# A change to a kernel

A Trainium2 kernel in Tile. Each change is traced through the code before it is run; then its result is given, and at the end why.

## The inputs

From the reference program:

~~~python
D_MODEL = 1024
BATCH = 1
SEQ = 512
DEPTH = 4
N_MIXERS = 3
EXPAND = 2
D_INNER = EXPAND * D_MODEL
POOL_WINDOWS = (2, 4, 8, 16)
N_POOL_GROUPS = len(POOL_WINDOWS)
POOL_GROUP = D_INNER // N_POOL_GROUPS
CONV_WIDTH = 3
N_HEADS = 16
QK_NOPE_DIM = 128
QK_ROPE_DIM = 64
V_HEAD_DIM = D_INNER // N_HEADS
Q_LORA_RANK = 384
KV_LORA_RANK = 256
MLA_IN_DIM = Q_LORA_RANK + KV_LORA_RANK + QK_ROPE_DIM + D_INNER
ATTN_SCALE = (QK_NOPE_DIM + QK_ROPE_DIM) ** -0.5
ROPE_BASE = 10000.0
Q_BLOCK = 128
NORM_EPS = 1e-6
MAX_POS_OFFSET = 1024
N_POOL = (DEPTH + 2) // 3
N_CONV = (DEPTH + 1) // 3
N_MLA = DEPTH // 3
kernel_name = "hybrid_pool_conv_mla_gated_trunk"
_drawn_inputs = setup_inputs
def setup_inputs(seed: int = 0) -> dict:
    key = jax.random.key(seed)
    ks = jax.random.split(key, 20)
    def normal(k, shape, scale):
        return jax.random.normal(k, shape, jnp.float32) * scale
    def gain(k, shape):
        return 1.0 + 0.02 * jax.random.normal(k, shape, jnp.float32)
    x = normal(ks[0], (BATCH, SEQ, D_MODEL), 1.0)
    offset = jax.random.randint(ks[1], (BATCH, 1), 0, MAX_POS_OFFSET, dtype=jnp.int32)
    positions = (offset + jnp.arange(SEQ, dtype=jnp.int32)[None, :]).astype(jnp.int32)
    return {
        "x": x,
        "positions": positions,
        "pool_norm": gain(ks[2], (N_POOL, D_MODEL)),
        "pool_w_in": normal(ks[3], (N_POOL, D_MODEL, 2 * D_INNER), D_MODEL ** -0.5),
        "pool_w_grp": normal(ks[4], (N_POOL, N_POOL_GROUPS, POOL_GROUP, POOL_GROUP), POOL_GROUP ** -0.5),
        "pool_scale": gain(ks[5], (N_POOL, D_INNER)),
        "pool_w_out": normal(ks[6], (N_POOL, D_INNER, D_MODEL), D_INNER ** -0.5),
        "conv_norm": gain(ks[7], (N_CONV, D_MODEL)),
        "conv_w_in": normal(ks[8], (N_CONV, D_MODEL, 4 * D_INNER), D_MODEL ** -0.5),
        "conv_w": normal(ks[9], (N_CONV, CONV_WIDTH, D_INNER), CONV_WIDTH ** -0.5),
        "conv_w_out": normal(ks[10], (N_CONV, D_INNER, D_MODEL), D_INNER ** -0.5),
        "mla_norm": gain(ks[11], (N_MLA, D_MODEL)),
        "mla_w_in": normal(ks[12], (N_MLA, D_MODEL, MLA_IN_DIM), D_MODEL ** -0.5),
        "mla_q_norm": gain(ks[13], (N_MLA, Q_LORA_RANK)),
        "mla_w_q_up": normal(ks[14], (N_MLA, Q_LORA_RANK, N_HEADS * (QK_NOPE_DIM + QK_ROPE_DIM)), Q_LORA_RANK ** -0.5),
        "mla_kv_norm": gain(ks[15], (N_MLA, KV_LORA_RANK)),
        "mla_w_kv_up": normal(ks[16], (N_MLA, KV_LORA_RANK, N_HEADS * (QK_NOPE_DIM + V_HEAD_DIM)), KV_LORA_RANK ** -0.5),
        "mla_w_out": normal(ks[17], (N_MLA, D_INNER, D_MODEL), D_INNER ** -0.5),
        "final_norm": gain(ks[18], (D_MODEL,)),
    }
def setup_inputs(seed=0):
    import zlib
    import numpy as np
    out = dict(_drawn_inputs(seed))
    spreads = {}
    factors = {'pool_scale': 3.72,
     'conv_norm': 2.807,
     'mla_norm': 8.0,
     'mla_q_norm': 8.0,
     'mla_kv_norm': 8.0,
     'final_norm': 2.901}
    for name, (base, spread) in spreads.items():
        noise = np.random.default_rng([zlib.crc32(name.encode()), seed]).standard_normal(out[name].shape)
        drawn = base * np.exp(spread * noise) if base else spread * noise
        out[name] = __import__('jax').numpy.asarray(drawn.astype(out[name].dtype))
    for name, factor in factors.items():
        out[name] = (out[name] * factor).astype(out[name].dtype)
    return out
~~~

## The kernel

This version passes the check below. Parts that the changes do not touch are left out, as marked.

~~~python
from contextlib import ExitStack
import numpy as np
import concourse.bass as bass
import concourse.tile as tile
from concourse import mybir
from concourse._compat import with_exitstack
F32 = mybir.dt.float32
F32R = mybir.dt.float32r
I32 = mybir.dt.int32
AF = mybir.ActivationFunctionType
ALU = mybir.AluOpType
PSUM = bass.MemoryType.PSUM
P = 128
S = 512
D = 1024
DI = 2048
KD = D // P
KI = DI // P
NT = S // P
H = 16
DN = 128
DR = 64
QL = 384
KVL = 256
EPS = 1e-6
SCALE = float((DN + DR) ** -0.5)
WINDOWS = (2, 4, 8, 16)
# ... lines 28 to 34 stand in the diff
PC = {}
_n = 0
for _name, _w in (
    ("pool_norm0", 8), ("pool_norm1", 8), ("conv_norm", 8), ("mla_norm", 8),
    ("q_norm", 3), ("kv_norm", 2), ("pool_scale0", 16), ("pool_scale1", 16),
# ... lines 40 to 42 left out
    _n += _w
NPAR = _n
C_ID, C_MASK, C_INV, C_FREQ, C_SIGN, NCON = 0, 128, 640, 704, 705, 706
@with_exitstack
# ... lines 47 to 55 stand in the diff
    def nm(s):
        cnt[0] += 1
# ... lines 58 to 71 stand in the diff
    nc.scalar.activation(act0, act0, AF.Silu)
    ident = con[:, C_ID : C_ID + P]
    maskw = con[:, C_MASK : C_MASK + S]
    ones = cp.tile([P, P], F32R, name="ones")
# ... lines 76 to 101 stand in the diff
        nc.tensor.matmul(pwarm, dummy[:, :P], dummy, start=True, stop=True)
    def pcol(name, i):
        return par[:, PC[name][0] + i : PC[name][0] + i + 1]
    def split(src, s, eng="act", w=S):
        h, l = ut(s + "h", F32R, w), ut(s + "l", F32R, w)
        if eng == "act":
            nc.scalar.activation(h, src, AF.Copy)
        else:
# ... lines 110 to 127 stand in the diff
        nc.tensor.matmul(out, ah, bl, start=False, stop=False)
        nc.tensor.matmul(out, al, bh, start=False, stop=last)
    def mtile(out, wh, wl, xs, k0=0, kn=KD, ktot=KD, stride=P, off=0):
        for k in range(kn):
            c = slice(k * stride + off, k * stride + off + P)
            mm3(out, wh[:, c], wl[:, c], *xs[k0 + k], first=(k0 + k == 0), last=(k0 + k == ktot - 1))
    class Stats:
        def __init__(self, dim, n):
            self.dim, self.n, self.i, self.sum = dim, n, 0, None
        def add(self, t):
            sq = ut("sq")
            nc.scalar.activation(sq, t, AF.Square)
            if self.sum is None:
                self.sum = sq
            else:
                eng = nc.vector if self.i == self.n - 1 else nc.gpsimd
                eng.tensor_tensor(out=self.sum, in0=self.sum, in1=sq, op=ALU.add)
            self.i += 1
            if self.i == self.n:
                self.parts = split(self.sum, "ss")
        def rows(self):
            st = ps("st")
            for t in self.parts:
# ... lines 151 to 157 stand in the diff
                )
            r = sp.tile([P, NT], F32, tag="sr", name=nm("sr"))
            nc.gpsimd.tensor_tensor(out=r, in0=v, in1=mhalf, op=ALU.pow)
            return r
        def start(self):
            r = self.rows()
            rh = sp.tile([P, NT], F32R, tag="rh", name=nm("rh"))
            nc.vector.tensor_copy(rh, r)
            nc.vector.tensor_tensor(out=r, in0=r, in1=f(rh), op=ALU.subtract)
            self.dg = []
            for t in (f(rh), r):
                dg = ut("dg", F32R)
                for i in range(NT):
                    nc.vector.tensor_scalar_mul(dg[:, i * P : (i + 1) * P], ident, t[:, i : i + 1])
                self.dg.append(dg)
        def bcast(self):
            pr = ps("pr")
            nc.tensor.matmul(pr, ones, self.dg[0], start=True, stop=False)
            nc.tensor.matmul(pr, ones, self.dg[1], start=False, stop=True)
            R = ut("R")
            nc.scalar.activation(R, pr, AF.Copy)
# ... lines 179 to 242 stand in the diff
                    lo = 2 * d - 1
                    nc.gpsimd.tensor_tensor(out=nx[:, lo:], in0=cur[:, lo:], in1=cur[:, lo - d : S + PAD - d], op=ALU.add)
                    cur, d = nx, 2 * d
                pd = ut("pd")
                nc.vector.scalar_tensor_tensor(out=pd, in0=cur[:, PAD:], scalar=1.0 / w, in1=u[:, PAD:], op0=ALU.mult, op1=ALU.subtract)
                hd = sp.tile([P, PAD], F32, tag="hd", name=nm("hd"))
# ... lines 249 to 259 stand in the diff
                    for e in range(2):
# ... lines 261 to 318 stand in the diff
        ang, n0, nh, t = ut("ang"), ut("n0"), ut("nh"), ut("t")
        sin, cos = cp.tile([P, S], F32, name="sin"), cp.tile([P, S], F32, name="cos")
        ts = nc.vector.tensor_scalar
        nc.vector.tensor_copy(t, pi)
        ts(out=ang, in0=t, scalar1=con[:, C_FREQ : C_FREQ + 1], scalar2=None, op0=ALU.mult)
        mg = 1.5 * 2.0**23
        ts(out=n0, in0=ang, scalar1=float(1 / (2 * np.pi)), scalar2=mg, op0=ALU.mult, op1=ALU.add)
        ts(out=n0, in0=n0, scalar1=mg, scalar2=None, op0=ALU.subtract)
        mh = mg * 2048.0
        ts(out=nh, in0=n0, scalar1=mh, scalar2=None, op0=ALU.add)
        ts(out=nh, in0=nh, scalar1=mh, scalar2=None, op0=ALU.subtract)
        nc.vector.tensor_tensor(out=n0, in0=n0, in1=nh, op=ALU.subtract)
        c1 = 6.28125
        c2 = float(np.float32(round((2 * np.pi - c1) * 2.0**21) / 2.0**21))
        c3 = float(2 * np.pi - c1 - c2)
        r = ang
        for c in (c1, c2, c3):
            for n in (nh, n0):
                nc.vector.scalar_tensor_tensor(out=r, in0=n, scalar=-c, in1=r, op0=ALU.mult, op1=ALU.add)
        pi32 = float(np.nextafter(np.float32(np.pi), np.float32(0)))
        ts(out=r, in0=r, scalar1=pi32, scalar2=-pi32, op0=ALU.min, op1=ALU.max)
        nc.scalar.activation(sin, r, AF.Sin)
        hp = cp.tile([P, 1], F32, name="hp")
        nc.gpsimd.memset(hp, float(np.pi / 2))
        ts(out=t, in0=r, scalar1=-1.0, scalar2=None, op0=ALU.mult)
        nc.vector.tensor_tensor(out=t, in0=t, in1=r, op=ALU.max)
        nc.scalar.activation(cos, t, AF.Sin, scale=-1.0, bias=hp)
        return cos, sin
    def mla_layer(xn, cos, sin):
        win = a["mla_in"]
# ... lines 349 to 362 stand in the diff
            nc.vector.tensor_tensor(out=kr0, in0=kr0, in1=cos, op=ALU.mult)
# ... lines 364 to 374 stand in the diff
            for i, t in enumerate(tiles):
                n = ut("ln")
# ... lines 377 to 394 stand in the diff
        vs, qrs, qk, sm, tt = {}, {}, {}, {}, {}
        hold, last = {}, {}
        def values(g):
            wh, wl = wchunk(wv[g], pool=True)
            for tk in range(NT):
                pv = ps("pv")
                for k in range(2):
                    ts_ = slice(tk * P, (tk + 1) * P)
                    xh, xl = kvl[k]
                    c = slice(k * S, (k + 1) * S)
                    nc.tensor.matmul(pv, xh[:, ts_], wh[:, c], start=(k == 0), stop=False)
                    nc.tensor.matmul(pv, xh[:, ts_], wl[:, c], start=False, stop=False)
                    nc.tensor.matmul(pv, xl[:, ts_], wh[:, c], start=False, stop=(k == 1))
                vs[g, tk] = split(pv, "v")
        def qrope(g):
            wh, wl = wchunk(wq[8 + g], 768, pool=True)
            ab = []
            for e in range(2):
                pa = ps("pa")
                mtile(pa, wh, wl, ql, kn=3, ktot=3, stride=2 * P, off=e * P)
                t = ut("qr")
                nc.scalar.activation(t, pa, AF.Copy)
                ab.append(t)
            A, B = ab
            t1, t2 = ut("t1"), ut("t2")
            nc.vector.tensor_tensor(out=t1, in0=A, in1=cos, op=ALU.mult)
            nc.vector.tensor_tensor(out=t2, in0=B, in1=sin, op=ALU.mult)
            nc.vector.tensor_tensor(out=t1, in0=t1, in1=t2, op=ALU.subtract)
            nc.vector.tensor_tensor(out=t2, in0=B, in1=cos, op=ALU.mult)
# ... lines 424 to 426 left out
            order = [parts[0], parts[2], parts[1], parts[3]]
            for hh in range(4):
                st = ut("qrs", F32R)
# ... lines 430 to 443 left out
        def scores(h):
# ... lines 445 to 449 left out
            for i in range(NT - 1, -1, -1):
# ... lines 451 to 458 left out
                pt = views[i]
# ... lines 460 to 470 left out
        def turn_p(h):
            pts = sm.pop(h)
            tt[h] = []
            t0, t1, t2 = [ut("th", F32R), ut("tl", F32R)], [ut("th", F32R), ut("tl", F32R)], ut("th", F32R)
            views = [t0, [t[:, : 3 * P] for t in t1], [t2[:, : 2 * P], t2[:, 2 * P :]], [t[:, 3 * P :] for t in t1]]
            for j in range(NT):
                lo = j * P
                pj = ps("pj")
                for i in range(j, NT):
                    nc.tensor.transpose(pj[:, i * P : (i + 1) * P], pts[i][:, lo : lo + P], ident)
                th, tl = views[j]
                nc.scalar.activation(th, pj[:, lo:], AF.Copy)
                nc.vector.tensor_tensor(out=tl, in0=pj[:, lo:], in1=f(th), op=ALU.subtract)
                tt[h].append((th, tl))
        def mix(h):
            po = ps("po")
            dv = slice((h % 4) * P, (h % 4 + 1) * P)
            for j, (th, tl) in enumerate(tt.pop(h)):
                lo = j * P
                vh, vl = vs[h // 4, j]
                nc.tensor.matmul(po[:, lo:], vh[:, dv], th, start=(j == 0), stop=False)
                nc.tensor.matmul(po[:, lo:], vh[:, dv], tl, start=False, stop=False)
                nc.tensor.matmul(po[:, lo:], vl[:, dv], th, start=False, stop=(j == NT - 1))
            nc.vector.tensor_tensor(out=szs[h], in0=po, in1=szs[h], op=ALU.mult)
        ys = []
        def split_y(eng=nc.vector):
            h, l = ut("yh", F32R), ut("yl", F32R)
            t = szs[len(ys)]
            nc.scalar.activation(h, t, AF.Copy)
            eng.tensor_tensor(out=l, in0=t, in1=f(h), op=ALU.subtract)
            ys.append((h, l))
# ... lines 502 to 508 stand in the diff
                if g < 3:
                    if (e, pos) == VALUES_AT[g]:
                        values(g + 1)
                    if (e, pos) == ROTARY_AT[g]:
# ... lines 513 to 522 left out
            if h >= SPLIT_Y_FROM:
                for _ in range(2):
                    split_y(nc.gpsimd)
            if h + 1 == H:
                o0 = ps("o")
                out_half(a["mla_out"], ys, 0, 0, o0, pool=True)
            turn_p(h)
            extra(4)
        mix(H - 1)
        while len(ys) < H:
# ... lines 533 to 576 stand in the diff
    def turn(g):
        for c in range(2):
            pt = ps("xt")
            for q in range(4):
                nc.tensor.transpose(pt[:, q * P : (q + 1) * P], xt[4 * c + q][:, g * P : (g + 1) * P], ident)
# ... lines 582 to 592 stand in the diff
        nc.vector.tensor_tensor(out=t, in0=po, in1=t, op=ALU.add)
# ... lines 594 to 626 stand in the diff
        b = slice(i * P, (i + 1) * P)
# ... lines 628 to 638 stand in the diff
            nc.scalar.activation(fsq[:, c], t[:, c], AF.Square, accum_out=acc)
            nc.vector.scalar_tensor_tensor(out=v, in0=acc, scalar=1.0 / D, in1=v, op0=ALU.mult, op1=ALU.add)
        r = sp.tile([P, 1], F32, tag="fr", name=nm("fr"))
        nc.gpsimd.tensor_tensor(out=r, in0=v, in1=mhalf[:, 0:1], op=ALU.pow)
        for c in range(2):
            if c:
                nc.vector.tensor_tensor(out=t, in0=t, in1=gf[1], op=ALU.mult)
            o = ut("fo")
            if c:
                nc.scalar.activation(o, t, AF.Copy, scale=r)
            else:
                nc.vector.tensor_scalar_mul(o, xtok[i, c], r)
            (nc.scalar if c else nc.sync).dma_start(a["out"][i * P : (i + 1) * P, c * S : (c + 1) * S], o)
def _constants():
    con = np.zeros((P, NCON), np.float32)
    con[:, C_ID : C_ID + P] = np.eye(P, dtype=np.float32)
    q, k = np.arange(P)[:, None], np.arange(P)[None, :]
    con[:, C_MASK + S - P : C_MASK + S] = np.where(k <= q, 0.0, -1e30).astype(np.float32)
    t = np.arange(1, PAD + 1, dtype=np.float32)
    for g, w in enumerate(WINDOWS):
        con[:, C_INV + PAD * g : C_INV + PAD * (g + 1)] = np.float32(1.0) / np.minimum(t, np.float32(w))
    freq = (ROPE_BASE ** (-np.arange(0, DR, 2) / DR)).astype(np.float32)
    con[:, C_FREQ] = np.tile(freq, P // 32)
    con[:, C_SIGN] = np.tile(np.repeat(np.array([-1.0, 1.0], np.float32), 32), 2)
    return con
def _layout(i):
# ... lines 665 to 673 stand in the diff
        "xT": i["x"][0].T,
        "positions": i["positions"],
        "con": _constants(),
        "par": np.concatenate(
            [cols(i["pool_norm"][0]), cols(i["pool_norm"][1]), cols(i["conv_norm"][0]), cols(i["mla_norm"][0]),
# ... lines 679 to 696 stand in the diff
    out["q_up"] = np.concatenate([nope, rot], axis=0)
    kv = i["mla_w_kv_up"][0].reshape(2, P, H, 2, P)
    for n, e in (("k_up", 0), ("v_up", 1)):
        out[n] = kv[:, :, :, e].reshape(2, P, 4, S).transpose(2, 1, 0, 3).reshape(4, P, CH)
    return {k: np.ascontiguousarray(v) for k, v in out.items()}
# ... lines 702 to 708 stand in the diff
        for k, v in arrays.items()
    }
    aps["out"] = nc.dram_tensor("out", (S, D), F32, kind="ExternalOutput").ap()
    with tile.TileContext(nc, schedule_with_timeline_sim=True) as tc:
        trunk_kernel(tc, aps)
    r = _run(nc, [arrays], core_ids=[0])
    return np.asarray(r.results[0]["out"]).reshape(1, S, D)
~~~

## The check

Each version is built for the chip and then run in the instruction-level simulator with its race detector on. The run must end, and the outputs must be finite and agree with the reference within bounds. A version can fail by a data race, a semaphore race, a deadlock, NaN or inf, wrong values, a read of memory that it has not written, or a refusal by the build. The simulator fills memory that was never written with NaN and refuses most reads of bytes that still belong to an earlier tile. Tile gives a tile its slot at its first write; tiles of one tag take their slots in the order in which the code first writes them, while other ready work may be reordered; a deadlock over slots is found when the kernel is built.

## Change 1, to the kernel above

~~~diff
--- before.py
+++ after.py
@@ -28,7 +28,11 @@
 ROPE_BASE = 10000.0
 PAD = 16
 CH = 1024
+HS = S // 2
+KK = KD // 2
 WARM = 8
+NU = 72
+BUFS = {"wr": 5, "wh": 4, "ws": 2, "xg": 1}
 VALUES_AT = ((0, 3), (2, 0), (2, 0))
 ROTARY_AT = ((2, 1), (1, 1), (1, 1))
 SPLIT_Y_FROM = 10
@@ -47,9 +51,8 @@
 def trunk_kernel(ctx: ExitStack, tc: tile.TileContext, a):
     nc = tc.nc
     cp = ctx.enter_context(tc.tile_pool(name="cp", bufs=1))
-    xp = ctx.enter_context(tc.tile_pool(name="xp", bufs=1))
-    wp = ctx.enter_context(tc.tile_pool(name="wp", bufs=3))
-    up = ctx.enter_context(tc.tile_pool(name="up", bufs=67))
+    wp = ctx.enter_context(tc.tile_pool(name="wp", bufs=1))
+    up = ctx.enter_context(tc.tile_pool(name="up", bufs=NU))
     sp = ctx.enter_context(tc.tile_pool(name="sp", bufs=4))
     pp = ctx.enter_context(tc.tile_pool(name="pp", bufs=8, space=PSUM))
     cnt = [0]
@@ -58,14 +61,20 @@
         return f"{s}_{cnt[0]}"
     def ut(s, dt=F32, w=S):
         return up.tile([P, S + PAD], dt, tag="u", name=nm(s))[:, :w]
+    def wt(s, tag, dt=F32R, w=CH):
+        return wp.tile([P, CH], dt, tag=tag, name=nm(s), bufs=BUFS[tag])[:, :w]
+    def halves(t):
+        return t.rearrange("p (a b) -> p a b", b=HS)
+    def twice(t):
+        return t.unsqueeze(1).to_broadcast([P, 2, HS])
     def ps(s):
         return pp.tile([P, S], F32, tag="ps", name=nm(s))
     def f(t):
         return t.bitcast(F32)
     con = cp.tile([P, NCON], F32, name="con")
     par = cp.tile([P, NPAR], F32, name="par")
-    xt = [xp.tile([P, S], F32, name=f"x{m}") for m in range(KD)]
-    dummy = cp.tile([P, S], F32R, name="dummy")
+    xt = [ut("x") for m in range(KD)]
+    dummy = ut("dummy", F32R)
     nc.vector.memset(f(dummy), 0.0)
     act0 = cp.tile([P, 1], F32, name="act0")
     nc.gpsimd.memset(act0, 0.0)
@@ -76,26 +85,22 @@
     nc.gpsimd.memset(f(ones), 1.0)
     mhalf = cp.tile([P, NT], F32, name="mhalf")
     nc.gpsimd.memset(mhalf, -0.5)
-    raw0 = {}
+    def load_pair(src):
+        r, r4, s13 = wt("wr", "wr"), wp.tile([P, S], F32R, tag="wq", name=nm("wq"), bufs=2), wt("s13", "wr")
+        nc.sync.dma_start(f(r), src[:, :CH])
+        nc.sync.dma_start(f(r4), src[:, CH + S :])
+        for q in range(2):
+            nc.sync.dma_start(f(s13)[:, q * S : (q + 1) * S], src[:, CH : CH + S])
+        nc.gpsimd.dma_start(f(s13), src[:, :CH], accum_op=ALU.add)
+        return r, r4, s13
     def load_x(m):
         nc.sync.dma_start(xt[m], a["xT"][m * P : (m + 1) * P, :])
-    def load_w(m, hf):
-        raw0[m, hf] = ut("wr")
-        nc.sync.dma_start(raw0[m, hf], a["pool_in0"][m][:, hf * S : (hf + 1) * S])
     load_x(0)
     nc.sync.dma_start(par, a["par"])
-    load_w(0, 0)
-    load_w(1, 0)
-    for m in range(1, 4):
+    load_x(1)
+    loaded = [load_pair(a["pool_in0"][0])]
+    for m in range(2, KD):
         load_x(m)
-    load_w(0, 1)
-    load_w(1, 1)
-    for m in range(4, KD):
-        load_x(m)
-    raw2 = []
-    for m in (2, 3):
-        raw2.append(wp.tile([P, CH], F32, tag="wr", name=nm("wr")))
-        nc.sync.dma_start(raw2[-1], a["pool_in0"][m])
     nc.sync.dma_start(con, a["con"])
     pwarm = ps("warm")
     for i in range(WARM):
@@ -110,18 +115,16 @@
             nc.vector.tensor_copy(h, src)
         nc.vector.tensor_tensor(out=l, in0=src, in1=f(h), op=ALU.subtract)
         return h, l
-    def wchunk(src, width=CH, pool=False, raw=None):
-        if raw is None:
-            raw = wp.tile([P, CH], F32, tag="wr", name=nm("wr"))[:, :width]
-            nc.sync.dma_start(raw, src)
-        h = wp.tile([P, CH], F32R, tag="wh", name=nm("wh"))[:, :width]
-        l = wp.tile([P, CH], F32R, tag="wl", name=nm("wl"))[:, :width]
+    def wchunk(src, width=CH, pool=False):
+        l = wt("wr", "wr", w=width)
+        nc.sync.dma_start(f(l), src)
+        h = wt("wh", "wh", w=width)
         if pool:
-            nc.gpsimd.tensor_scalar(out=h, in0=raw, scalar1=1.0, scalar2=1.0, op0=ALU.mult, op1=ALU.mult)
-            nc.gpsimd.tensor_tensor(out=l, in0=raw, in1=f(h), op=ALU.subtract)
+            nc.gpsimd.tensor_scalar(out=h, in0=f(l), scalar1=1.0, scalar2=1.0, op0=ALU.mult, op1=ALU.mult)
+            nc.gpsimd.tensor_tensor(out=l, in0=f(l), in1=f(h), op=ALU.subtract)
         else:
-            nc.scalar.activation(h, raw, AF.Copy)
-            nc.vector.tensor_tensor(out=l, in0=raw, in1=f(h), op=ALU.subtract)
+            nc.scalar.activation(h, f(l), AF.Copy)
+            nc.vector.tensor_tensor(out=l, in0=f(l), in1=f(h), op=ALU.subtract)
         return h, l
     def mm3(out, ah, al, bh, bl, first, last):
         nc.tensor.matmul(out, ah, bh, start=first, stop=False)
@@ -151,7 +154,7 @@
                 nc.tensor.matmul(st, ones, t, start=(t is self.parts[0]), stop=(t is self.parts[1]))
             v = sp.tile([P, NT], F32, tag="sv", name=nm("sv"))
             for i in range(NT):
-                d = sp.tile([P, P], F32, tag="sd", name=nm("sd"))
+                d = sp.tile([P, P], F32, tag="sd", name=nm("sd"), bufs=2)
                 nc.vector.tensor_tensor_reduce(
                     out=d, in0=st[:, i * P : (i + 1) * P], in1=ident, scale=1.0 / self.dim, scalar=EPS,
                     op0=ALU.mult, op1=ALU.add, accum_out=v[:, i : i + 1],
@@ -179,64 +182,154 @@
             return R
     class XNorm:
         def __init__(self, gain):
-            self.gain, self.xs, self.st = gain, [], Stats(D, KD)
+            self.gain, self.fm, self.st = gain, [], Stats(D, KD)
         def add(self, m, stats=True):
-            g = pcol(self.gain, m)
-            h, l = ut("xh", F32R), ut("xl", F32R)
-            nc.scalar.activation(h, xt[m], AF.Identity, scale=g)
-            nc.vector.scalar_tensor_tensor(out=l, in0=xt[m], scalar=g, in1=f(h), op0=ALU.mult, op1=ALU.subtract)
-            self.xs.append((h, l))
+            if m % 2 == 0:
+                self.xg = wt("xg", "xg", F32)
+            nc.scalar.activation(self.xg[:, m % 2 * S : (m % 2 + 1) * S], xt[m], AF.Identity, scale=pcol(self.gain, m))
             if stats:
                 self.st.add(xt[m])
+            if m % 2:
+                self.forms(m // 2)
+        def forms(self, kk):
+            xg, F = self.xg, {}
+            if kk % 2 == 0:
+                self.b21 = ut("b21h", F32R), ut("b21l", F32R)
+            c = slice(kk % 2 * HS, (kk % 2 + 1) * HS)
+            def both(src, names):
+                h, l = ut("fh", F32R), ut("fl", F32R)
+                nc.scalar.activation(halves(h), src, AF.Copy)
+                nc.vector.tensor_tensor(out=halves(l), in0=src, in1=halves(f(h)), op=ALU.subtract)
+                for q, n in enumerate(names):
+                    F[n] = h[:, q * HS : (q + 1) * HS], l[:, q * HS : (q + 1) * HS]
+            both(xg.rearrange("p (a b) -> p a b", b=S)[:, :, HS:], ("B12", "B22"))
+            d1, d2 = ut("d1"), ut("d2")
+            nc.vector.tensor_tensor(out=halves(d1), in0=halves(xg[:, HS : 3 * HS]), in1=twice(xg[:, :HS]), op=ALU.subtract)
+            stt = nc.vector.scalar_tensor_tensor
+            stt(out=d2[:, :HS], in0=d1[:, :HS], scalar=-1.0, in1=xg[:, S : S + HS], op0=ALU.mult, op1=ALU.subtract)
+            stt(out=d2[:, HS:], in0=d2[:, :HS], scalar=-1.0, in1=xg[:, S + HS :], op0=ALU.mult, op1=ALU.subtract)
+            both(halves(d1), ("N1", "T3"))
+            both(halves(d2), ("N2", "T4"))
+            h, l = self.b21[0][:, c], self.b21[1][:, c]
+            nc.scalar.activation(h, xg[:, S : S + HS], AF.Copy)
+            nc.vector.tensor_tensor(out=l, in0=xg[:, S : S + HS], in1=f(h), op=ALU.subtract)
+            F["B21"] = h, l
+            self.fm.append(F)
+    def weights(src, loaded=None):
+        r, r4, s13 = loaded or load_pair(src)
+        def high(t, h):
+            nc.scalar.activation(h, f(t), AF.Copy)
+            return h
+        def low(t, h):
+            nc.vector.tensor_tensor(out=t, in0=f(t), in1=f(h), op=ALU.subtract)
+            return h, t
+        ha, hc, hs = high(r, wt("ah", "wh")), high(r4, ut("ch", F32R)), high(s13, wt("sh", "wh"))
+        s24 = wt("s24", "ws")
+        nc.vector.tensor_tensor(out=f(s24)[:, :S], in0=f(s13)[:, :S], in1=f(r)[:, S:], op=ALU.add)
+        nc.vector.tensor_tensor(out=f(s24)[:, S:], in0=f(s24)[:, :S], in1=f(r4), op=ALU.add)
+        ht = high(s24, wt("th", "ws"))
+        A, A12, S13, S24 = low(r, ha), low(r4, hc), low(s13, hs), low(s24, ht)
+        def part(hl, q):
+            return [t[:, q * S : (q + 1) * S] for t in hl]
+        return {"A22": part(A, 0), "A11": part(A, 1), "A12": A12, "S1": part(S13, 0), "S3": part(S13, 1),
+                "S2": part(S24, 0), "S4": part(S24, 1)}
+    def product(pair, w, xf, what, form, out, begin=False, end=False, after=None):
+        wh, wl = w[what]
+        one = None
+        for kk in range(KK):
+            c = slice(kk * P, (kk + 1) * P)
+            xh, xl = xf[kk][form]
+            i = nc.tensor.matmul(out, wh[:, c], xh, start=begin and kk == 0, stop=False, skip_group_check=True)
+            if one is None:
+                one = i.ins
+                if after is not None:
+                    tc.add_manual_dep(one, after.name, mybir.DependencyInfo(mybir.DependencyClass.NoSync, mybir.DependencyReason.DATA), reason="flags")
+            nc.tensor.matmul(out, wh[:, c], xl, start=False, stop=False, skip_group_check=True)
+            nc.tensor.matmul(out, wl[:, c], xh, start=False, stop=end and kk == KK - 1, skip_group_check=True)
+        return one
+    def seven(w, xf):
+        bx, bv = ps("bx"), ps("bv")
+        X, Y, V, Z = bx[:, :HS], bx[:, HS:], bv[:, HS * 0 : HS], bv[:, HS:]
+        ue, ee = ut("ue"), ut("ee")
+        def snap(dst, src):
+            nc.scalar.activation(dst, src, AF.Copy)
+        first = product(0, w, xf, "A11", "B12", X, begin=True)
+        second = product(0, w, xf, "A12", "B22", Z, begin=True)
+        snap(ue[:, HS:], X)
+        product(0, w, xf, "A22", "T4", Y, after=first)
+        product(0, w, xf, "S1", "N1", V, after=second)
+        snap(ee[:, HS:], Y)
+        product(0, w, xf, "S2", "N2", X)
+        snap(ee[:, :HS], V)
+        product(0, w, xf, "S4", "B21", V, end=True)
+        snap(ue[:, :HS], X)
+        product(0, w, xf, "S3", "T3", X, end=True)
+        E, O = ut("E"), ut("O")
+        nc.vector.tensor_tensor(out=E, in0=bv, in1=ue, op=ALU.add)
+        nc.vector.tensor_tensor(out=halves(O), in0=twice(X), in1=halves(ee), op=ALU.add)
+        return E, O
     class Layer:
-        def __init__(self, xn, at=(1, 3)):
+        def __init__(self, xn, at=(1, 2)):
             self.xn, self.R, self.n, self.posts, self.at = xn, None, 0, [], at
-        def tile(self, src, what, post, pt=None, raw=None):
-            if pt is None:
-                wh, wl = wchunk(src, raw=raw)
-                pt = ps(what)
-                mtile(pt, wh, wl, self.xn.xs)
+        def pair(self, src, post, loaded=None):
+            E, O = seven(weights(src, loaded), self.xn.fm)
             self.n += 1
             if self.n == self.at[0]:
                 self.xn.st.start()
-            self.posts.append((post, pt))
+            self.posts.append((post, E, O))
             if self.n == self.at[1]:
                 self.R = self.xn.st.bcast()
+                self.Rn = ut("Rn")
+                nc.scalar.mul(self.Rn, self.R, -1.0)
             if self.R is not None:
-                for fn, t in self.posts:
-                    fn(t)
+                for fn, *t in self.posts:
+                    fn(*t)
                 self.posts = []
-    def out_half(w, ys, m, hf, o, pool=False, after=()):
+    def out_half(w, ys, m, hf, o, pool=False, after=(), alone=False):
         with ExitStack() as es:
             for i in after:
                 es.enter_context(tc.issue_after(i))
             wh, wl = wchunk(w[m, hf], pool=pool)
-        mtile(o, wh, wl, ys, k0=8 * hf, kn=8, ktot=KI)
-    def out_proj(w, ys, gain, o0=None, after=()):
+        if alone:
+            mtile(o, wh, wl, ys, kn=8, ktot=8)
+        else:
+            mtile(o, wh, wl, ys, k0=8 * hf, kn=8, ktot=KI)
+    def split_all(ys):
+        for i, y in enumerate(ys):
+            ys[i] = split(y, "y")
+    def out_part(w, ys, hf, xn=None):
+        split_all(ys)
+        for m in range(KD):
+            o = ps("o")
+            out_half(w, ys, m, hf, o, alone=True)
+            nc.vector.tensor_tensor(out=xt[m], in0=o, in1=xt[m], op=ALU.add)
+            if xn is not None:
+                xn.add(m)
+    def out_proj(w, ys, gain, o0, after=()):
         xn = XNorm(gain)
         for m in range(KD):
-            if m == 0 and o0 is not None:
+            if m == 0:
                 o = o0
             else:
                 o = ps("o")
                 out_half(w, ys, m, 0, o, after=after if m < 2 else ())
-            out_half(w, ys, m, 1, o, pool=m == 0 and o0 is not None)
+            out_half(w, ys, m, 1, o, pool=m == 0)
             nc.vector.tensor_tensor(out=xt[m], in0=o, in1=xt[m], op=ALU.add)
             xn.add(m)
         return xn
     def tmul(dst, src, R):
         nc.vector.tensor_tensor(out=dst, in0=src, in1=R, op=ALU.mult)
-    def pool_layer(j, xn, mid=None, pre=(), at=(1, 3)):
+    def pool_layer(j, xn, half, mid=None, loaded=(), at=(1, 2)):
         win, wg = a[f"pool_in{j}"], a[f"pool_grp{j}"]
         ys = []
         ly = Layer(xn, at)
-        pre, later = list(pre), []
+        loaded, later = list(loaded), []
         for g, w in enumerate(WINDOWS):
             pooled, szs = [], []
-            def post_u(pu):
+            def pool_u(pu, R):
                 u = up.tile([P, S + PAD], F32, tag="u", name=nm("u"))
                 nc.gpsimd.memset(u[:, :PAD], 0.0)
-                tmul(u[:, PAD:], pu, ly.R)
+                tmul(u[:, PAD:], pu, R)
                 cur, d = u, 1
                 while d < w:
                     nx = up.tile([P, S + PAD], F32, tag="u", name=nm("s"))
@@ -249,11 +342,14 @@
                 nc.vector.tensor_tensor(out=hd, in0=cur[:, PAD : 2 * PAD], in1=con[:, C_INV + PAD * g : C_INV + PAD * (g + 1)], op=ALU.mult)
                 nc.vector.tensor_tensor(out=pd[:, :PAD], in0=hd, in1=u[:, PAD : 2 * PAD], op=ALU.subtract)
                 pooled.append(split(pd, "pl"))
-            def post_z(pz):
-                sz = ut("sz")
-                tmul(sz, pz, ly.R)
-                nc.scalar.activation(sz, sz, AF.Silu)
-                szs.append(sz)
+            def post_u(E, O):
+                pool_u(E, ly.R)
+                pool_u(O, ly.Rn)
+            def post_z(E, O):
+                for t, R in ((E, ly.R), (O, ly.Rn)):
+                    tmul(t, t, R)
+                    nc.scalar.activation(t, t, AF.Silu)
+                    szs.append(t)
             def mix(g=g, pooled=pooled, szs=szs):
                 for mm in range(2):
                     wh, wl = wchunk(wg[g, mm])
@@ -261,58 +357,54 @@
                         i = 2 * mm + e
                         pm = ps("pm")
                         mtile(pm, wh, wl, pooled, kn=4, ktot=4, stride=2 * P, off=e * P)
-                        y = ut("y")
+                        y = szs[i]
                         nc.vector.scalar_tensor_tensor(out=y, in0=pm, scalar=pcol(f"pool_scale{j}", 4 * g + i), in1=szs[i], op0=ALU.mult, op1=ALU.mult)
-                        ys.append(split(y, "y"))
-            for i in range(4):
-                ly.tile(win[4 * g + i], "pu", post_u, pre.pop(0) if pre else None, raw2.pop(0) if j == 0 and g == 0 and i >= 2 else None)
-                if i == 1 and later:
+                        ys.append(y)
+                if g % 2:
+                    half(g // 2, ys[-8:])
+            for i in range(2):
+                ly.pair(win[4 * g + i], post_u, loaded.pop(0) if loaded else None)
+                if later and i == 0:
                     later.pop()()
-            for i in range(4):
-                ly.tile(win[KI + 4 * g + i], "pz", post_z)
+            for i in range(2):
+                ly.pair(win[4 * g + 2 + i], post_z)
             later.append(mix)
+            if mid is not None:
+                mid(g)
             if g == 3:
                 later.pop()()
-            if mid is not None:
-                mid(g)
-        return ys
-    def conv_layer(xn):
+    def conv_layer(xn, half):
         win = a["conv_in"]
         ys = []
         ly = Layer(xn)
         R2 = []
         for i in range(KI):
             cur = {}
-            def post_c(pc):
+            def post_ch(c, hn):
                 if not R2:
                     R2.append(ut("R2"))
-                    nc.gpsimd.tensor_tensor(out=R2[0], in0=ly.R, in1=ly.R, op=ALU.mult)
-                cur["t"] = ut("t")
-                tmul(cur["t"], pc, R2[0])
-            def post_h(ph):
+                    nc.gpsimd.tensor_tensor(out=R2[0], in0=ly.R, in1=ly.Rn, op=ALU.mult)
+                tmul(c, c, R2[0])
                 ch = up.tile([P, S + PAD], F32, tag="u", name=nm("ch"))
                 nc.gpsimd.memset(ch[:, :PAD], 0.0)
-                nc.vector.tensor_tensor(out=ch[:, PAD:], in0=ph, in1=cur["t"], op=ALU.mult)
+                nc.vector.tensor_tensor(out=ch[:, PAD:], in0=hn, in1=c, op=ALU.mult)
                 cv = cur["cv"] = ut("cv")
                 cw = [pcol("conv_w", 16 * q + i) for q in range(3)]
-                nc.vector.tensor_scalar_mul(cv, ch[:, PAD - 2 : PAD - 2 + S], cw[0])
+                nc.scalar.activation(cv, ch[:, PAD - 2 : PAD - 2 + S], AF.Identity, scale=cw[0])
                 nc.vector.scalar_tensor_tensor(out=cv, in0=ch[:, PAD - 1 : PAD - 1 + S], scalar=cw[1], in1=cv, op0=ALU.mult, op1=ALU.add)
                 nc.vector.scalar_tensor_tensor(out=cv, in0=ch[:, PAD:], scalar=cw[2], in1=cv, op0=ALU.mult, op1=ALU.add)
-            def post_b(pb):
-                y = cur["y"] = ut("yb")
-                nc.vector.tensor_tensor(out=y, in0=pb, in1=cur["cv"], op=ALU.mult)
+            def post_bz(b, zn):
+                y = cur["cv"]
+                nc.vector.tensor_tensor(out=y, in0=b, in1=y, op=ALU.mult)
                 nc.gpsimd.tensor_tensor(out=y, in0=y, in1=ly.R, op=ALU.mult)
-            def post_z(pz):
-                sz, y = ut("sz"), cur["y"]
-                tmul(sz, pz, ly.R)
-                nc.scalar.activation(sz, sz, AF.Silu)
-                nc.vector.tensor_tensor(out=y, in0=y, in1=sz, op=ALU.mult)
-                ys.append(split(y, "y"))
-            ly.tile(win[KI + i], "pc", post_c)
-            ly.tile(win[2 * KI + i], "ph", post_h)
-            ly.tile(win[i], "pb", post_b)
-            ly.tile(win[3 * KI + i], "pz", post_z)
-        return ys
+                tmul(zn, zn, ly.Rn)
+                nc.scalar.activation(zn, zn, AF.Silu)
+                nc.vector.tensor_tensor(out=y, in0=y, in1=zn, op=ALU.mult)
+                ys.append(y)
+            ly.pair(win[2 * i], post_ch)
+            ly.pair(win[2 * i + 1], post_bz)
+            if i % 8 == 7:
+                half(i // 8, ys[-8:])
     def rope_tables():
         pi = cp.tile([P, S], I32, name="posi")
         nc.sync.dma_start(pi, a["positions"].broadcast_to((P, S)))
@@ -349,14 +441,19 @@
         ly = Layer(xn)
         lat, szs, kr = [], [], []
         skv, sq_ = Stats(KVL, 2), Stats(QL, 3)
-        def post_lat(pl):
-            t = ut("lat")
-            tmul(t, pl, ly.R)
+        def latent(t, R):
+            tmul(t, t, R)
             lat.append(t)
             (skv if len(lat) <= 2 else sq_).add(t)
+        def post_lat(E, O):
+            latent(E, ly.R)
+            latent(O, ly.Rn)
+        def post_lat_kr(E, O):
+            latent(E, ly.R)
+            post_kr(O)
         def post_kr(pl):
-            kr0, ksw = ut("kr0"), ut("ksw")
-            tmul(kr0, pl, ly.R)
+            kr0, ksw = pl, ut("ksw")
+            tmul(kr0, pl, ly.Rn)
             for q in range(4):
                 s = q ^ 1
                 nc.sync.dma_start(ksw[32 * q : 32 * q + 32, :], kr0[32 * s : 32 * s + 32, :])
@@ -364,11 +461,11 @@
             nc.vector.scalar_tensor_tensor(out=ksw, in0=ksw, scalar=con[:, C_SIGN : C_SIGN + 1], in1=sin, op0=ALU.mult, op1=ALU.mult)
             nc.vector.tensor_tensor(out=kr0, in0=kr0, in1=ksw, op=ALU.add)
             kr.extend(split(kr0, "kr"))
-        def post_z(pz):
-            sz = ut("sz")
-            tmul(sz, pz, ly.R)
-            nc.scalar.activation(sz, sz, AF.Silu)
-            szs.append(sz)
+        def post_z(E, O):
+            for t, R in ((E, ly.R), (O, ly.Rn)):
+                tmul(t, t, R)
+                nc.scalar.activation(t, t, AF.Silu)
+                szs.append(t)
         def normed(st, tiles, gain):
             Rl = st.bcast()
             out = []
@@ -377,18 +474,17 @@
                 nc.vector.scalar_tensor_tensor(out=n, in0=t, scalar=pcol(gain, i), in1=Rl, op0=ALU.mult, op1=ALU.mult)
                 out.append(split(n, "ln"))
             return out
-        for m in range(5):
-            ly.tile(win[m], "pl", post_lat)
-        ly.tile(win[5], "pl", post_kr)
-        for i in range(KI - 1):
-            ly.tile(win[6 + i], "pz", post_z)
-            if i == 1:
+        for m in range(2):
+            ly.pair(win[m], post_lat)
+        ly.pair(win[2], post_lat_kr)
+        for i in range(KD - 1):
+            ly.pair(win[3 + i], post_z)
+            if i == 0:
                 skv.start()
+            elif i == 1:
+                sq_.start()
+                kvl = normed(skv, lat[0:2], "kv_norm")
             elif i == 2:
-                sq_.start()
-            elif i == 4:
-                kvl = normed(skv, lat[0:2], "kv_norm")
-            elif i == 5:
                 ql = normed(sq_, lat[2:5], "q_norm")
         krh, krl = kr
         wq, wk, wv = a["q_up"], a["k_up"], a["v_up"]
@@ -502,7 +598,7 @@
         qrope(0)
         values(0)
         stage_a(0)
-        ly.tile(win[6 + KI - 1], "pz", post_z)
+        ly.pair(win[3 + KD - 1], post_z)
         for h in range(H):
             g, e = divmod(h, 4)
             def extra(pos):
@@ -533,44 +629,20 @@
             split_y()
         return ys, o0, [i.ins for i in last.values()]
     xn = XNorm("pool_norm0")
-    w0, pre = {}, [ps("pu") for _ in range(2)]
-    def split_w(m, hf, c, copy):
-        src, (h, l) = raw0[m, hf][:, c], w0[m, hf]
-        copy(h[:, c], src)
-        nc.vector.tensor_tensor(out=l[:, c], in0=src, in1=f(h)[:, c], op=ALU.subtract)
-    for k in range(KD):
-        hf = k // 4
-        c = slice((k % 4) * P, (k % 4 + 1) * P)
-        for m in range(2):
-            if k % 4 == 0:
-                w0[m, hf] = ut("wh", F32R), ut("wl", F32R)
-        if k == 0:
-            split_w(0, 0, slice(0, P), nc.vector.tensor_copy)
-            xn.add(k, stats=False)
-            split_w(1, 0, slice(0, P), nc.vector.tensor_copy)
-            for m in range(2):
-                split_w(m, 0, slice(P, S), nc.vector.tensor_copy if m == 0 else nc.scalar.copy)
-        else:
-            xn.add(k, stats=False)
-            if k == 4:
-                for m in range(2):
-                    split_w(m, 1, slice(0, S), nc.scalar.copy)
-        for m in range(2):
-            wh, wl = w0[m, hf]
-            if k == m == 0:
-                xh, xl = xn.xs[0]
-                nc.tensor.matmul(pre[0], wh[:, c], xh, start=True, stop=False)
-                nc.tensor.matmul(pre[0], wl[:, c], xh, start=False, stop=False)
-                nc.tensor.matmul(pre[0], wh[:, c], xl, start=False, stop=False)
-                continue
-            mm3(pre[m], wh[:, c], wl[:, c], *xn.xs[k], first=(k == 0), last=(k == KD - 1))
+    for m in range(KD):
+        xn.add(m, stats=False)
     for m in range(KD):
         xn.st.add(xt[m])
-    ys = pool_layer(0, xn, pre=pre, at=(5, 6))
-    xn = out_proj(a["pool_out0"], ys, "conv_norm")
-    ys = conv_layer(xn)
+    def halves_of(w, gain):
+        nxt = XNorm(gain)
+        return nxt, lambda hf, ys: out_part(w, ys, hf, nxt if hf else None)
+    nxt, half = halves_of(a["pool_out0"], "conv_norm")
+    pool_layer(0, xn, half, loaded=loaded, at=(2, 3))
+    xn = nxt
+    nxt, half = halves_of(a["conv_out"], "mla_norm")
+    conv_layer(xn, half)
+    xn = nxt
     cos, sin = rope_tables()
-    xn = out_proj(a["conv_out"], ys, "mla_norm")
     ys, o0, after = mla_layer(xn, cos, sin)
     xn = out_proj(a["mla_out"], ys, "pool_norm1", o0, after)
     xtok = {}
@@ -582,11 +654,30 @@
             t = ut("xtok")
             nc.scalar.activation(t, pt, AF.Copy)
             xtok[g, c] = t
-    ys = pool_layer(1, xn, mid=turn)
+    w = a["pool_out1"]
+    def stream(c, hf):
+        pos = [ps("po") for _ in range(NT)]
+        for k in range(8):
+            if k % 2 == 0:
+                wh, wl = wchunk(w[c, 4 * hf + k // 2])
+            d = slice(k % 2 * S, (k % 2 + 1) * S)
+            yh, yl = ys[k]
+            for i in range(NT):
+                b = slice(i * P, (i + 1) * P)
+                mm3(pos[i], yh[:, b], yl[:, b], wh[:, d], wl[:, d], k == 0, k == 7)
+        return pos
+    def last_half(hf, tiles):
+        split_all(tiles)
+        ys[:] = tiles
+        if hf == 0:
+            for c in range(2):
+                for i, po in enumerate(stream(c, 0)):
+                    nc.vector.tensor_tensor(out=xtok[i, c], in0=po, in1=xtok[i, c], op=ALU.add)
+    ys = []
+    pool_layer(1, xn, last_half, mid=lambda g: [turn(2 * g + q) for q in range(2)] if g < 2 else None)
     gf = [ut("gf") for _ in range(2)]
     for c in range(2):
         nc.scalar.dma_start(gf[c], a["final_norm"][:, c * S : (c + 1) * S].broadcast_to((P, S)))
-    w = a["pool_out1"]
     ssq = sp.tile([P, 2 * NT + 1], F32, tag="ssq", name="ssq", bufs=1)
     def finish(i, c, po):
         t = xtok[i, c]
@@ -594,33 +685,16 @@
         sq = ut("fsq")
         nc.scalar.activation(sq, t, AF.Square, accum_out=ssq[:, 2 * i + c : 2 * i + c + 1])
         nc.gpsimd.tensor_tensor(out=t, in0=t, in1=gf[c], op=ALU.mult)
-    def token_tile(pos, half, i):
-        if half == 0 or i < NT - 1:
-            return [(pos[i], slice(0, S))]
-        return [(pos[i + q][:, : S // 2], slice(q * (S // 2), (q + 1) * (S // 2))) for q in range(2)]
-    def stream(half, kn):
-        pos = [ps("po") for _ in range(NT)]
-        if half == 1:
-            pos.append(ps("po"))
-        for k in range(kn):
-            if k % 2 == 0:
-                wh, wl = wchunk(w[half, k // 2])
-            c = slice(k % 2 * S, (k % 2 + 1) * S)
-            yh, yl = ys[k]
-            for i in range(NT):
-                b = slice(i * P, (i + 1) * P)
-                for o, d in token_tile(pos, half, i):
-                    mm3(o, yh[:, b], yl[:, b], wh[:, c][:, d], wl[:, c][:, d], k == 0, k == KI - 1)
-        return pos
-    pos = stream(0, KI)
-    for i in range(NT):
-        finish(i, 0, pos[i])
-    KS = 8
-    pos = stream(1, KS)
+    def token_tile(i):
+        if i < NT - 1:
+            return [(ps("po"), slice(0, S))]
+        return [(ps("po")[:, :HS], slice(q * HS, (q + 1) * HS)) for q in range(2)]
+    for i, po in enumerate(stream(0, 1)):
+        finish(i, 0, po)
     wres = {}
-    for kk in range(KS // 2, KI // 2):
-        raw = wp.tile([P, CH], F32, tag="wr", name=nm("wr"))
-        nc.sync.dma_start(raw, w[1, kk])
+    for kk in range(4):
+        raw = f(wt("wr", "wr"))
+        nc.sync.dma_start(raw, w[1, 4 + kk])
         for e in range(2):
             wres[2 * kk + e] = split(raw[:, e * S : (e + 1) * S], "w")
     for i in range(NT):
@@ -628,11 +702,11 @@
         t = xtok[i, 1]
         v = sp.tile([P, 1], F32, tag="fv", name=nm("fv"))
         nc.vector.tensor_scalar(out=v, in0=ssq[:, 2 * i : 2 * i + 1], scalar1=1.0 / D, scalar2=EPS, op0=ALU.mult, op1=ALU.add)
-        for q, (po, c) in enumerate(token_tile(pos, 1, i)):
-            for k in range(KS, KI):
+        for q, (po, c) in enumerate(token_tile(i)):
+            for k in range(8):
                 yh, yl = ys[k]
                 wh, wl = wres[k]
-                mm3(po, yh[:, b], yl[:, b], wh[:, c], wl[:, c], False, k == KI - 1)
+                mm3(po, yh[:, b], yl[:, b], wh[:, c], wl[:, c], k == 0, k == 7)
             nc.vector.tensor_tensor(out=t[:, c], in0=po, in1=t[:, c], op=ALU.add)
             fsq = ut("fsq")
             acc = ssq[:, 2 * i + 1 + q : 2 * i + 2 + q]
@@ -665,9 +739,13 @@
     i = {k: np.asarray(v) for k, v in i.items()}
     def cols(v):
         return v.reshape(-1, P).T
-    def w_in(w):
+    def w_pair(w):
         k, n = w.shape
-        return w.reshape(k // P, P, n // P, P).transpose(2, 1, 0, 3).reshape(n // P, P, k)
+        t = w.reshape(k // P // 2, 2, P, n // P // 2, 2, P).transpose(3, 4, 1, 2, 0, 5)
+        t = np.stack([t[:, 1, 1], t[:, 0, 0], t[:, 1, 0], t[:, 0, 1]], axis=2)
+        return t.reshape(n // P // 2, P, 2 * k)
+    def order(w, tiles):
+        return np.concatenate([w[:, t * P : (t + 1) * P] for t in tiles], axis=1)
     def w_out(w):
         return w.reshape(2, 8, P, 8, P).transpose(3, 0, 2, 1, 4).reshape(8, 2, P, CH)
     out = {
@@ -679,18 +757,18 @@
              cols(i["mla_q_norm"][0]), cols(i["mla_kv_norm"][0]), cols(i["pool_scale"][0]), cols(i["pool_scale"][1]),
              *[cols(i["conv_w"][0][q]) for q in range(3)]], axis=1),
         "final_norm": i["final_norm"][None, :],
-        "conv_in": w_in(i["conv_w_in"][0]),
+        "conv_in": w_pair(order(i["conv_w_in"][0], [q * KI + t for t in range(KI) for q in (1, 2, 0, 3)])),
         "conv_out": w_out(i["conv_w_out"][0]),
         "mla_out": w_out(i["mla_w_out"][0]),
         "pool_out0": w_out(i["pool_w_out"][0]),
         "pool_out1": i["pool_w_out"][1].reshape(8, 2, P, 2, S).transpose(3, 0, 2, 1, 4).reshape(2, 8, P, CH),
     }
     for j in range(2):
-        out[f"pool_in{j}"] = w_in(i["pool_w_in"][j])
+        out[f"pool_in{j}"] = w_pair(order(i["pool_w_in"][j], [KI * q + 4 * g + t for g in range(4) for q in range(2) for t in range(4)]))
         out[f"pool_grp{j}"] = i["pool_w_grp"][j].reshape(4, 4, P, 2, 2 * P).transpose(0, 3, 2, 1, 4).reshape(4, 2, P, CH)
     w = i["mla_w_in"][0]
     rope = w[:, QL + KVL : QL + KVL + DR]
-    out["mla_in"] = w_in(np.concatenate([w[:, QL : QL + KVL], w[:, :QL], rope, rope, w[:, QL + KVL + DR :]], axis=1))
+    out["mla_in"] = w_pair(np.concatenate([w[:, QL : QL + KVL], w[:, :QL], rope, rope, w[:, QL + KVL + DR :]], axis=1))
     q = i["mla_w_q_up"][0].reshape(3, P, H, DN + DR)
     nope = q[..., :DN].reshape(3, P, 8, 2 * P).transpose(2, 1, 0, 3).reshape(8, P, 768)
     rot = q[..., DN:].reshape(3, P, 4, 4, 2, 32).transpose(2, 1, 0, 4, 3, 5).reshape(4, P, 768)
@@ -702,7 +780,7 @@
 def kernel(**inputs):
     import concourse.bacc as _bacc
     from concourse.bass_utils import run_bass_kernel_spmd as _run
-    nc = _bacc.Bacc("TRN2", target_bir_lowering=False, num_devices=1)
+    nc = _bacc.Bacc("TRN2", target_bir_lowering=False, num_devices=1, dynamic_dma_scratch_size=8192)
     arrays = {f"in_{k}": v for k, v in _layout(inputs).items()}
     aps = {
         k[3:]: nc.dram_tensor(k, v.shape, mybir.dt.from_np(v.dtype), kind="ExternalInput").ap()
~~~

### Trace

1. The hunks, in diff order.
- Constants: HS=256, KK=4, NU=72, BUFS wr 5, wh 4, ws 2, xg 1.
- Pools: `xp` goes. `wp` gets per-tag bufs. `up` goes from 67 to 72. `xt` (8 tiles) and `dummy` move into tag "u".
- Loads: `load_pair` fills wr, wq and wr, with an accumulating gpsimd DMA. `wchunk` works in place. `sd` gets 2 bufs.
- XNorm: `xs` becomes `fm` through `forms`. New `weights`, `product`, `seven` use banks bx and bv. `Layer.pair` replaces `tile`.
- Output projections split into halves. Pool, conv and MLA layers take pairs, with `Rn` = -R. The tail `stream` is rewritten.
- Host layout: `w_pair`, `order`. DMA scratch becomes 8192.

2. Space. "u": 72 × 2112 = 152064 B. wp: 5×4096 + 4×4096 + 2×4096 + 4096 + 2×2048 = 53248. cp: con 2848, par 480, ones 512, sin/cos/posi 6144, four small ones about 96, so about 10080. sp as printed: about 2000. The sum is about 217400. The Trainium skill gives 224 KiB active per partition and a 16 KiB scratch; with the scratch set to 8192, 221184 remain. About 3.8 KB are left for sp tags in unprinted lines. Space is no finding.

3. Does the layout match `load_pair`? `w_pair` transposes to (n pair, n parity, k parity, P, k pair, P) and stacks [1,1], [0,0], [1,0], [0,1]: A22, A11, A21, A12, 512 columns each. `r` = A22|A11, `r4` = A12, `s13` gets A21 twice, then adds A22|A11: S1=A21+A22, S3=A21+A11. `s24` = S1+A11, then +A12. The reads of `f(r)` and `f(s13)` stand before `low` rewrites them. Accumulate on gpsimd in fp32 is the SWDGE feature that the Trainium skill's DMA page names; Tile orders it behind the two plain writes.

4. Algebra. `d1` = B12-B11, B21-B11. `d2[:HS]` = -(B12-B11)-B21 = N2. `d2[HS:]` = -N2-B22 = B21-B11+B12-B22 = T4. With token columns swapped and the second row negated, this is Winograd's form: X=P1, Z=P2, Y=-P4, V=P5, then X+=P6, V+=P3, X+=P7. `E = bv + ue` gives [P5+P3+P1+P6 | P2+P1], row one. `O` = X+[P5 | -P4], the negative of row two. `Rn` repairs the sign. This closes as correct.

5. PSUM bits. `first` has start=True on X and clears the whole bank bx; Y is written with start False. The manual edge `after=first` puts Y's first matmul behind that clear, and V's behind `second` in bv. TensorE matmuls complete in program order by the Trainium skill. Y's first write therefore finds clear bits and overwrites. The snaps between products are reads in a bank that Tile serialises. `O` reads only X from PSUM, with `ee` in SBUF.

6. Order of tiles. Pool: group g has pairs 4g, 4g+1 for u and 4g+2, 4g+3 for z, matching `order`. At at=(2,3) the delayed posts flush at n=3, still g=0, so `w`, `g` and `pooled` are the right ones. Conv: q in (1,2,0,3) gives (c,h),(b,z). R·Rn = -R² times -h gives the right sign. The flush at n=2 is still i=0.

7. Weight slots. One pair takes two wr, two wh, two ws. The next pair's ws writes wait for the previous pair's products, which depend on nothing later. xg with one buffer: `forms(kk)` reads it before the next `wt("xg")` is written. No cycle there.

8. Tag "u" in the pool layer. `fm`: `both` is called 3 times per kk with 2 tiles each, 4 kk, so 24; `b21` adds 2 for kk=0 and 2 for kk=2. Total 28. Add xt 8, R and Rn 2: 38. At g=2 after pair 0: pooled of g1 8, szs 4, ys of g0 4, pooled of g2 4, so 58 plus transients; under 72. `half(0)` holds 16 split tiles plus 4 pooled: 58. Conv: 38 + R2 + 16 = 55 at the first `half`. These close.

9. Tag "u" in the MLA layer, where one pair is postponed: `qrope(0)`, `values(0)`, `stage_a(0)`, then `ly.pair(win[3 + KD - 1], post_z)`. Which tiles are live when `values(0)` is written?
- `fm`: all 28, since the last pair's products read B12, B22, T4, N1, N2, B21, T3 for every kk.
- xt: 8, read by `out_proj` after the layer.
- R and Rn: 2, read by the last `post_z`.
- szs: `range(KD - 1)` gives 7 pairs, 14 tiles E and O kept in place for `mix`.
- kvl: 2 splits, 4 tiles, read by later `values`. ql: 3 splits, 6 tiles, read by later `qrope`. kr: 2.
The sum is 28+8+2+14+4+6+2 = 64.

10. `qrope(0)` writes `st = ut("qrs", F32R)` for each of four heads. The lines that store and read them are left out. If all four stay for the heads, 68 are live. `values(0)` runs tk=0..3 with `vs[g, tk] = split(pv, "v")`, two tiles each: tk=0 gives 70, tk=1 gives 72, tk=2 needs a 73rd.

11. Does the conclusion hang on the left-out qrs lines? Leave them at zero: 64 + 8 = 72 after `values(0)`. The last pair then needs `ut("ch", F32R)` in `weights`, `ue`, `ee`, `E`, `O`. The 28 form tiles are released only after its products. The first of those, "A11"·"B12", needs no new u tile, but all of `fm` is free only when A22, S1, S2, S4, S3 and A12 have run. A12 reads `hc`, the "ch" tile, for which no slot is left. B22 and others stay held, and no form pair from `both` is wholly free: B12 shares tiles with B22, whose product is the one with A12. X's later product also waits for the snap into `ue`.

12. Can anything else release a slot first? vs[0, *] is read only by `mix(h)` of heads 0 to 3, which needs `th`/`tl` tiles from `turn_p`, first written later in the code. szs[h] is read in `mix`. xt waits for the output projection. Since tiles of one tag take slots in code order, none of these later tiles can overtake. Other lifetimes (kvl, ql, kr) are needed by later groups. Nothing frees.

13. Was there room before? `xs` held 16, xt was in its own pool, R 1, szs 15, latents 12: 44, plus 8 and 4 is 56 of 67. The change adds 12 for the forms, 8 for xt, 1 for Rn, less 1 for szs: +20 against +5 slots. The count is consistent with the earlier version fitting and this one not.

14. The tail: the `stream` halves use k in 0..7 with `4 * hf + k // 2`; `wres` reads chunks 4 to 7 of c=1; xtok takes the hf=0 part for both c. `ys[:] = tiles` holds the split tiles. No fault there.

15. Weighing. The algebra, bits, layout and space hold. The "u" pool lacks slots around the postponed z pair, on every schedule, since slot order follows the code. The forecast is a slot deadlock that the build finds.

Verdict before the run: it deadlocks (chance of passing: 7 in 100).

### Result

The version deadlocked.

~~~text
DeadlockException: Deadlock detected!
Tile wq_2213_12877 (needed by I-12880, InstDMACopy from kernel.py::91) is waiting for a slot of tag 'wq' of pool 'wp' (bufs=2); all of that tag's slots are held by wq_1453_9706, wq_2189_12731.
Tile wr_1526_10045 (needed by I-10046, InstDMACopy from kernel.py::120) is waiting for a slot of tag 'wr' of pool 'wp' (bufs=5); all of that tag's slots are held by s13_1454_9707, wr_1442_9670, wr_1444_9675, wr_1452_9705, wr_1487_9904.
Tile vh_1437_9655 (needed by I-9657, InstActivation from kernel.py::113) is waiting for a slot of tag 'u' of pool 'up' (bufs=72); all of that tag's slots are held by E_1287_8716, E_1311_8866, E_1343_9033, E_1368_9179, E_1382_9302, E_1396_9425, E_1410_9548, O_1288_8717, O_1312_8867, O_1344_9034, O_1369_9180, O_1383_9303, O_1397_9426, O_1411_9549, R_1247_8439, Rn_1248_8441, b21h_1139_7846, b21h_1175_8028, b21l_1140_7847, b21l_1176_8029, fh_1141_7848, fh_1145_7857, fh_1147_7861, fh_1158_7938, fh_1162_7947, fh_1164_7951, fh_1177_8030, fh_1181_8039, fh_1183_8043, fh_1196_8124, fh_1200_8133, fh_1202 [cut]
Tile wh_1488_9906 (needed by I-9907, InstTensorScalarPtr from kernel.py::123) is waiting for a slot of tag 'wh' of pool 'wp' (bufs=4); all of that tag's slots are held by ah_1455_9713, sh_1457_9717, wh_1443_9672, wh_1445_9677.
If the tiles on a line above must be live at the same time, raise bufs= for their tag or give some of them another tag.
  line 790, in kernel: with tile.TileContext(nc, schedule_with_timeline_sim=True) as tc:
~~~

## Trying a fix

Steps 9 and 10 found it: vh_1437_9655 is the 73rd tile of tag "u". The seven E, seven O, R_1247, Rn_1248 and b21h/fh tiles in its list, which is cut, wait for the pair behind values(0). That pair must come before qrope(0).

~~~diff
--- before.py
+++ after.py
@@ -596,8 +596,8 @@
             eng.tensor_tensor(out=l, in0=t, in1=f(h), op=ALU.subtract)
             ys.append((h, l))
+        ly.pair(win[3 + KD - 1], post_z)
         qrope(0)
         values(0)
         stage_a(0)
-        ly.pair(win[3 + KD - 1], post_z)
         for h in range(H):
             g, e = divmod(h, 4)
~~~

Before qrope(0) the pair meets 64 live tiles and adds at most five, so it fits in 72. Its products then free the 28 form tiles, and its `post_z` frees R and Rn. The main risk is the head phase: xt now takes 8 of 72 slots, leaving 64 where the earlier version had 67, and the left-out lines of scores and stage_a hide the exact peak. A second slot deadlock there is quite possible. Chance of passing: 58 in 100.

The patched version was refused by the build.

~~~text
DOES NOT COMPILE: [INTERNAL_ERROR] [NCC_INLA001] Unhandled exception with message: === BIR verification failed ===
Reason: Instruction output is consumed by FP32r matmult I-256 but is not rounded to FP32r
Instruction: I-95
Opcode: DMACopy
Instruction Source: (DMACopy: I-95)Source Kernel "kernel:"File "kernel.py",line 90
Output index: 0
Argument AP:
Access Pattern: [[1024,128],[1,1024]]
Offset: 0
Memory Location: {wr_10_92}@SB<0,18400>(128x4096)#Internal DebugInfo: <wr_10_92||[128, 1024]>
[cut]
~~~

### A second try, on top of the first

The slot deadlock is gone; the build now shows a fault that it hid. I-95 is the DMA into wr_10, the tile `r` of the first `load_pair`, at line 90. It writes all 1024 columns through `f(r)`, so unrounded. `low` later writes the rounded low part over the same tile, and a float32r matmul, I-256, reads it. The overwrite evidently does not satisfy the verifier, which likely judges every writer of the memory location. The change brought this in by working in place; before it `wchunk` kept `raw` and `l` apart. The same slip stands in `r4`, `s13`, `s24` and `wchunk`. The repair gives each of these low parts a tile that only a rounding instruction writes. Taking those tiles from the tags in use adds no space; `s24` moves to "wr", so two "ws" slots suffice.

~~~diff
--- before.py
+++ after.py
@@ -117,13 +117,14 @@
         return h, l
     def wchunk(src, width=CH, pool=False):
-        l = wt("wr", "wr", w=width)
-        nc.sync.dma_start(f(l), src)
+        raw = f(wt("wr", "wr", w=width))
+        nc.sync.dma_start(raw, src)
         h = wt("wh", "wh", w=width)
+        l = wt("wl", "wr", w=width)
         if pool:
-            nc.gpsimd.tensor_scalar(out=h, in0=f(l), scalar1=1.0, scalar2=1.0, op0=ALU.mult, op1=ALU.mult)
-            nc.gpsimd.tensor_tensor(out=l, in0=f(l), in1=f(h), op=ALU.subtract)
+            nc.gpsimd.tensor_scalar(out=h, in0=raw, scalar1=1.0, scalar2=1.0, op0=ALU.mult, op1=ALU.mult)
+            nc.gpsimd.tensor_tensor(out=l, in0=raw, in1=f(h), op=ALU.subtract)
         else:
-            nc.scalar.activation(h, f(l), AF.Copy)
-            nc.vector.tensor_tensor(out=l, in0=f(l), in1=f(h), op=ALU.subtract)
+            nc.scalar.activation(h, raw, AF.Copy)
+            nc.vector.tensor_tensor(out=l, in0=raw, in1=f(h), op=ALU.subtract)
         return h, l
     def mm3(out, ah, al, bh, bl, first, last):
@@ -221,13 +222,15 @@
             nc.scalar.activation(h, f(t), AF.Copy)
             return h
-        def low(t, h):
-            nc.vector.tensor_tensor(out=t, in0=f(t), in1=f(h), op=ALU.subtract)
-            return h, t
+        def low(t, h, l):
+            nc.vector.tensor_tensor(out=l, in0=f(t), in1=f(h), op=ALU.subtract)
+            return h, l
         ha, hc, hs = high(r, wt("ah", "wh")), high(r4, ut("ch", F32R)), high(s13, wt("sh", "wh"))
-        s24 = wt("s24", "ws")
+        s24 = wt("s24", "wr")
         nc.vector.tensor_tensor(out=f(s24)[:, :S], in0=f(s13)[:, :S], in1=f(r)[:, S:], op=ALU.add)
         nc.vector.tensor_tensor(out=f(s24)[:, S:], in0=f(s24)[:, :S], in1=f(r4), op=ALU.add)
         ht = high(s24, wt("th", "ws"))
-        A, A12, S13, S24 = low(r, ha), low(r4, hc), low(s13, hs), low(s24, ht)
+        l4 = wp.tile([P, S], F32R, tag="wq", name=nm("wq"), bufs=2)
+        A, A12 = low(r, ha, wt("al", "wr")), low(r4, hc, l4)
+        S13, S24 = low(s13, hs, wt("sl", "wr")), low(s24, ht, wt("tl", "ws"))
         def part(hl, q):
             return [t[:, q * S : (q + 1) * S] for t in hl]
~~~

Every low part of the weights now lies in a tile that only a rounding instruction writes. In code order a pair holds at most four of the five "wr" slots, two "wq" and two "ws". `wchunk` needs one more "wr" slot for its raw tile; with two chunks held that makes four of five. No bytes are added. The risks are unseen holders in the left-out head lines, and faults that only the simulator shows, since nothing has run there yet. Chance of passing: 72 in 100.

The patched version passed the check.

The run confirms both repairs together; the patched version was not run on a chip. It cures both faults and gives up the last pair's place behind `qrope(0)`, `values(0)` and `stage_a(0)`, and the in-place low parts. The loop could take that pair as well. The first try says E and O "wait for the pair": they wait for `mix` and `split_y`; R, Rn and the forms wait for it. Its sentence that the pair must come before `qrope(0)` says more than was shown: the deadlock shows only that the pair cannot stay behind `values(0)`, and a place between the two was not tried. Room in the head phase was a guess at left-out lines.

## Why change 1 failed

The rule for the first fault is Tile's: slots of one tag go in code order, so no later tile can overtake the one that waits. The old postponed `ly.tile` was protected by needing only 16 `xs` tiles, with `xt` in its own pool.

The second fault has a rule of the build: what a float32r matmul consumes has to be written rounded to float32r. Here a full overwrite with the rounded low part was not enough, while a separate tile for it was. That the build looks at every writer of a tile, whatever the order, is inferred from the refusal and the pass. The rule does not reach every write through `f(...)`: `nc.gpsimd.memset(f(ones), 1.0)` and `nc.vector.memset(f(dummy), 0.0)` fill tiles that float32r matmuls read, and the kernel with them passes. What the message names is the output of a DMA. Before the change `wchunk` loaded into an F32 tile that no matmul read, and wrote `l` only by a rounding instruction.

On a chip. The build stops while the instructions are being ordered, so no program exists and nothing reaches a chip.

The trace in hindsight. Steps 9 and 10 decided the deadlock. Step 10 rested on left-out lines for the four `qrs` tiles; the tile named fits that count, and step 11 showed a cycle even at zero. Step 13 recounts correctly: 56 plus 20 is 76, against 72.

Step 2 counts "four small ones about 96"; the printed lines have three, `act0`, `mhalf` and `hp`.

The trace missed the second fault. Step 1 notes that `wchunk` works in place and step 3 checks that the reads stand before `low` rewrites the tiles. The values are right in that order, but neither step asks whether the build accepts an unrounded write to a tile that a float32r matmul reads.

The patched version leaves `product`, `seven`, `forms` and the host layout as they were, and keeps the bytes per tag. Its pass therefore bears out steps 3 to 5 on layout, algebra and bits, and step 2 in that the space fits.

To carry over. When a change enlarges the operands that a postponed piece of work still reads, count every live tile of the shared tag at each first write between the old place and the postponed one, not only inside the layer's regular loop. When it makes a computation work in place, check every writer of the tile against the dtype that its matmuls need, not only the last writer; a DMA of unrounded data is the case refused here, and the constant memsets were accepted.
